# A change to a kernel

A Trainium2 kernel in Tile. Each change is traced through the code before it is run; then its result is given, and at the end why.

## The inputs

From the reference program:

~~~python
D_MODEL = 1024
BATCH = 1
SEQ = 512
DEPTH = 2
CTX_LEN = 256
GRID_W = 64
EPS = 1e-6
ROPE_BASE = 10000.0
Q_BLOCK = 128
f32 = jnp.float32
H_A = 4
DH_A = 64
DV_A = 2 * DH_A
A_W = H_A * DV_A
H_B = 4
DH_B = 128
B_W = H_B * DH_B
GDN_CHUNK = 64
CONV_K = 5
H_C = 8
DH_C = 128
WIN_R = 8
WIN_C = 16
MIX_ODD = H_C * DH_C
MIX_EVEN = A_W + B_W
EVEN_IN = 3 * A_W + 4 * B_W + 4 * H_B
EVEN_CUTS = [A_W, 2 * A_W, 3 * A_W, 3 * A_W + 3 * B_W, 3 * A_W + 4 * B_W]
FF_HIDDEN = ((8 * D_MODEL // 3 + 255) // 256) * 256
N_EVEN = (DEPTH + 1) // 2
N_ODD = DEPTH // 2
N_MIXERS = 3
PLE_DIM = 256
D_FF = 4 * D_MODEL
RMS_EPS = 1e-6
SC_WIDTH = 3
ATTN_HEAD_DIM = 128
ATTN_HEADS_PER_GROUP = D_MODEL // ATTN_HEAD_DIM
DILATED_PATTERNS = ((128, 1), (512, 4), (2048, 16))
N_ATTN_GROUPS = len(DILATED_PATTERNS)
ROPE_THETA = 500000.0
ROPE_DIM = ATTN_HEAD_DIM // 4
D_RNN = 1280
N_LRU_BLOCKS = 10
LRU_BLOCK = D_RNN // N_LRU_BLOCKS
LRU_CONV_WIDTH = 4
LRU_C = 8.0
_drawn_inputs = setup_inputs
def setup_inputs(seed=0):
    out = dict(first_inputs(seed))
    for name, value in second_inputs(seed + 1).items():
        if name != "x":
            out[name + "_2"] = value
    return out
def setup_inputs(seed=0):
    import zlib
    import numpy as np
    out = dict(_drawn_inputs(seed))
    spreads = {}
    factors = {'norm_mix': 7.424,
     'norm_ffn': 4.554,
     'diff_qk_gain': 8.0,
     'diff_lambda': 8.0,
     'diff_subln': 52.936,
     'gdn_norm': 8.0,
     'na_qk_gain': 8.0,
     'na_rpb': 64.0,
     'norm_ple_2': 200.0,
     'norm_mix_2': 7.492,
     'norm_mlp_2': 33.485,
     'p_2': 8.0,
     'attn_w_qkv_2': 3.185,
     'attn_w_o_2': 3.198,
     'ple_w_gate_2': 8.0,
     'ple_w_proj_2': 8.0}
    for name, (base, spread) in spreads.items():
        noise = np.random.default_rng([zlib.crc32(name.encode()), seed]).standard_normal(out[name].shape)
        drawn = base * np.exp(spread * noise) if base else spread * noise
        out[name] = __import__('jax').numpy.asarray(drawn.astype(out[name].dtype))
    for name, factor in factors.items():
        out[name] = (out[name] * factor).astype(out[name].dtype)
    return out
~~~

## The kernel

This version passes the check below. Parts that the changes do not touch are left out, as marked.

~~~python
from contextlib import ExitStack
import concourse.bass as bass
import concourse.tile as tile
from concourse import mybir
from concourse.masks import make_identity
F32 = mybir.dt.float32
FR = mybir.dt.float32r
I32 = mybir.dt.int32
AF = mybir.ActivationFunctionType
ALU = mybir.AluOpType
AX = mybir.AxisListType.X
P = 128
D = 1024
KT = 8
L = 512
C = 256
T = L + C
NTT = T // P
FF = 2816
EPS = 1e-6
LAM_INIT = 0.8 - 0.6
WST = 2
# ... lines 23 to 29 stand in the diff
LATE = 3
PARTS = 34
NOP0 = 7
NOP1 = 6
LATER = (0, 1, 1, 1, 0, 0)
RSQRT_BITS = 1597463007.0
TWO_PI = 6.283185307179586
PI_A = 6.28125
PI_B = 0.0019340515136718750
PI_C = 1.2556659146e-06
PI_LO = 3.1415925
def blk(w, k0, kt, c0, n):
    return w[k0 * P : (k0 + kt) * P, c0 : c0 + n].rearrange("(k p) n -> p k n", p=P), kt, n
def cols(views):
    ((h, l),) = views
    return [(h[:, :, c : c + P], l[:, :, c : c + P]) for c in range(0, h.shape[2], P)]
class Weights:
    def __init__(self, b):
        self.b = b
        self.desc = []
        self.loaded = []
        self.done = []
        self.pos = 0
        self.hold = False
        self.taken = False
    def load(self, i):
        b = self.b
        n = sum(kt * m for _, kt, m in self.desc[i][0])
        stage = b.wpool.tile([P, 2048], F32, tag="wst", name="wst", bufs=WST)
        off = 0
        for ap, kt, m in self.desc[i][0]:
            b.nc.sync.dma_start(stage[:, off : off + kt * m].rearrange("p (k n) -> p k n", k=kt), ap)
            off += kt * m
        self.loaded.append((stage, n))
    def split(self, i):
        b = self.b
        nc = b.nc
        stage, n = self.loaded[i]
        self.loaded[i] = None
        desc, raw = self.desc[i]
        if raw:
            ((_, kt, m),) = desc
            self.done.append(stage[:, :n].rearrange("p (k n) -> p k n", k=kt))
            return
        hi = b.wpool.tile([P, 2048], FR, tag="whi", name="whi", bufs=WSP)
        lo = b.wpool.tile([P, 2048], FR, tag="wlo", name="wlo", bufs=WSP)
        nc.scalar.copy(hi[:, :n], stage[:, :n])
        nc.vector.tensor_tensor(lo[:, :n], stage[:, :n], hi.bitcast(F32)[:, :n], ALU.subtract)
        views = []
        off = 0
        for ap, kt, m in desc:
            views.append(
                tuple(t[:, off : off + kt * m].rearrange("p (k n) -> p k n", k=kt) for t in (hi, lo))
            )
            off += kt * m
        self.done.append(views)
    def ahead(self):
        if self.hold:
            return
        while len(self.loaded) < min(len(self.desc), self.pos + WST + 1):
            self.load(len(self.loaded))
        while len(self.done) < min(len(self.desc), self.pos + WSP):
            if self.taken and not self.desc[len(self.done)][1]:
                break
            self.split(len(self.done))
    def get(self):
        self.ahead()
        v = self.done[self.pos]
        self.done[self.pos] = None
        self.pos += 1
        return v
class Builder:
    def __init__(self, ctx, tc, I, out):
        self.tc = tc
        self.nc = nc = tc.nc
        self.I = I
        self.out = out
        self.steps = []
        self.scopes = {}
        self.packs = {}
# ... lines 110 to 112 left out
        self.wpool = ctx.enter_context(tc.tile_pool(name="wpool", bufs=2))
        self.keep = ctx.enter_context(tc.tile_pool(name="keep", bufs=1))
        self.tmp = ctx.enter_context(tc.tile_pool(name="tmp", bufs=2))
# ... lines 116 to 141 left out
    def enter(self, scope, **pools):
        st = self.scopes[scope] = ExitStack()
        for name, (bufs, space, *side) in pools.items():
# ... lines 145 to 147 left out
            setattr(self, name, st.enter_context(self.tc.tile_pool(name=name, bufs=bufs, **kw)))
# ... lines 149 to 178 left out
        return self.tmp.tile([P, 1024], F32, tag="t", name="t", bufs=4)[:, :n]
    def x(self, k, c0, n):
        return self.XT[:, k, c0 : c0 + n] if c0 < L else self.XC[:, k, c0 - L : c0 - L + n]
    def evac(self, dst, src, scale=None):
        self.turn ^= 1
        if self.turn:
            if scale is None:
                self.nc.scalar.copy(dst, src)
# ... lines 187 to 192 left out
    def split(self, src, hi, lo):
        self.nc.scalar.copy(hi, src)
        self.nc.vector.tensor_tensor(lo, src, hi.bitcast(F32), ALU.subtract)
# ... lines 196 to 211 left out
    def product(self, tiles, xh, xl, k0, kt, segs, outs, first=True, last=True):
        nc = self.nc
        for k in range(kt):
            st = first and k == 0
            sp = last and k == kt - 1
            for t, (wh, wl) in enumerate(tiles):
                for s, (c0, n) in enumerate(segs):
                    nc.tensor.matmul(outs[t][s], wh[:, k, :], xh[:, k0 + k, c0 : c0 + n], start=st, stop=False)
                for s, (c0, n) in enumerate(segs):
                    nc.tensor.matmul(outs[t][s], wh[:, k, :], xl[:, k0 + k, c0 : c0 + n], start=False, stop=False)
                for s, (c0, n) in enumerate(segs):
                    nc.tensor.matmul(outs[t][s], wl[:, k, :], xh[:, k0 + k, c0 : c0 + n], start=False, stop=sp)
    def pair(self, tiles, xh, xl, k0=0, kt=KT, outs=None, first=True, last=True):
# ... lines 225 to 229 left out
    def full(self, tiles, xh, xl, k0=0, kt=KT, first=True, last=True):
# ... lines 231 to 235 left out
    def token_major(self, views, lhs_h, lhs_l, ntiles, consume, rate=1):
        nc = self.nc
        outs = [None] * (ntiles // 2)
        for kk in range(2):
            ((wh, wl),) = views[kk]
            for i in range(ntiles // 2):
                if kk == 0:
                    outs[i] = self.ps()
                for j in range(2):
                    o = outs[i][:, j * L : (j + 1) * L]
                    for k in range(4):
                        st = kk == 0 and k == 0
                        sp = kk == 1 and k == 3
                        nc.tensor.matmul(o, lhs_h(4 * kk + k, 2 * i + j), wh[:, k, :], start=st, stop=False)
# ... lines 250 to 284 left out
        def tile(k):
            t = self.t(n)
            for c0, m in segs:
                v = t[:, c0 : c0 + m]
                g, c = gain(k, c0 > 0), bias(k, c0 > 0)
                if grid and c0 == 0:
                    f = lambda a: a.rearrange("p (r c) -> p c r", c=64)
                    nc.vector.tensor_tensor(
                        v.rearrange("p (c r) -> p c r", r=8), f(self.x(k, c0, m)), f(rb[:, 0:L]), ALU.mult
                    )
                else:
                    nc.vector.tensor_tensor(v, self.x(k, c0, m), rb[:, c0 : c0 + m], ALU.mult)
                nc.scalar.activation(self.hh[:, k, c0 : c0 + m], v, AF.Identity, bias=c, scale=g)
                if k % 2:
                    nc.scalar.activation(v, v, AF.Identity, bias=c, scale=g)
                else:
                    nc.vector.tensor_scalar(v, v, g, c, ALU.mult, ALU.add)
            eng = nc.vector if k % 2 else nc.gpsimd
            eng.tensor_tensor(self.hl[:, k, :], t, self.hh[:, k, :].bitcast(F32), ALU.subtract)
# ... lines 304 to 313 left out
    def feed(self, k):
        nc = self.nc
        self.squares(k, 0, L)
        if self.gain is not None:
            g = self.vec(self.gain[0], self.gain[1] * KT + k)
            hi = self.next[0][:, k, :]
            nc.scalar.activation(hi, self.XT[:, k, :], AF.Copy, scale=g)
            nc.vector.scalar_tensor_tensor(
                self.next[1][:, k, :], self.XT[:, k, :], g, hi.bitcast(F32), ALU.mult, ALU.subtract
# ... lines 323 to 329 left out
    def sums(self, views):
        nc = self.nc
        ps = self.ps()
        for j, a in enumerate(views):
# ... lines 334 to 338 left out
    def later(self, use):
# ... lines 340 to 345 left out
        if self.seen == 2:
# ... lines 347 to 352 left out
            nc.scalar.copy(self.rb, ps[:, 0:L])
# ... lines 354 to 374 left out
    def ada_first(self):
        nc, w = self.nc, self.I["ada_w"][0]
        pe, act, dve = nc.tensor.engine, nc.scalar.engine, nc.vector.engine
        bufs = {"wst": WST, "whi": WSP, "wlo": WSP}
        def chunk(pair, r, *tags):
            for kk, tag in enumerate(tags):
                ap, kt, m = blk(w, 4 * kk, 4, pair[r] * 512, 512)
                st = self.wpool.tile([P, kt * m], F32, tag=tag, name=tag, bufs=bufs[tag])
                v = st.rearrange("p (k n) -> p k n", k=kt)
# ... lines 384 to 399 left out
    def ada_rows(self, v, part, after=None):
        nc = self.nc
        l, chunks, r, kk = part
        st, sp = r == kk == 0, r == len(chunks) - 1 and kk == 1
        if st:
# ... lines 405 to 407 left out
        with ExitStack() as order:
            if after is not None:
                order.enter_context(self.tc.issue_after(after))
            for k in range(4):
                if k == 1:
                    order.enter_context(self.tc.high_priority())
                nc.tensor.matmul(
                    ps[32 * k : 32 * k + 32, :], self.c2[:, a + 32 * k : a + 32 * k + 32], v[:, k, :],
                    start=st, stop=sp,
# ... lines 417 to 420 left out
        nc.scalar.copy(row, ps)
# ... lines 422 to 426 left out
        for r, n in enumerate(chunks):
# ... lines 428 to 449 left out
    def mod_norm(self, l, grid=False, first=None):
        G = self.tmp.tile([P, KT, 2], F32, tag="G", name="G")
# ... lines 452 to 456 left out
    def norm_steps(self, l, grid=False, fill=()):
# ... lines 458 to 462 left out
        for i, st in enumerate(steps):
            if i < len(parts):
                self.ada_step(parts[i])
            self.step(st)
# ... lines 467 to 473 left out
    def feed_mod(self, k, n):
        nc = self.nc
        hi, lo, _, G = self.feeds
        for z, (c0, m) in enumerate([(0, L)] + ([(L, C)] if n > L else [])):
            self.squares(k, c0, m, nc.gpsimd)
            g = G[:, k, z : z + 1]
            h = hi[:, k, c0 : c0 + m]
            nc.scalar.activation(h, self.x(k, c0, m), AF.Copy, scale=g)
            nc.vector.scalar_tensor_tensor(
                lo[:, k, c0 : c0 + m], self.x(k, c0, m), g, h.bitcast(F32), ALU.mult, ALU.subtract
            )
    def swiglu(self, l):
# ... lines 486 to 498 left out
        def product(tile):
            o = self.ps()
            hi, lo, _, _ = self.feeds
            self.product([tile], hi, lo, 0, KT, segs, [[o[:, a:e] for a, e in at]])
            return o
        parts = [(0, 8), (8, 7), (15, 7)]
        for q, (t0, nt) in enumerate(parts):
# ... lines 506 to 509 left out
            for i in range(nt):
                def up(v, i=i, start=q == 0 and i == 0):
# ... lines 512 to 517 left out
                    if start:
                        nc.scalar.copy(rb, self.rbcast(n)[:, 0:n])
# ... lines 520 to 525 left out
                    for z, (run, _) in enumerate(runs):
# ... lines 527 to 560 left out
        I = self.I
# ... lines 562 to 687 left out
def even_mixer(b):
# ... lines 689 to 695 left out
    def start():
# ... lines 697 to 701 left out
        pr = b.dt.tile([P, 2, 64], F32, name="lpr")
        nc.vector.tensor_tensor(pr, lv[:, 0::2, :], lv[:, 1::2, :], ALU.mult)
        s = b.dt.tile([P, 2], F32, name="lamt")
        nc.vector.tensor_reduce(s, pr, AX, ALU.add)
# ... lines 706 to 737 left out
    def qk(z):
        def consume(i, ps):
            xn = b.dt.tile([P, 2 * T], F32, tag="e", name="xn", bufs=2)[:, :1024]
            nc.scalar.copy(xn, ps)
# ... lines 742 to 791 left out
    def scores(h, j):
# ... lines 793 to 796 left out
        for m in range(2):
            rows = slice(64 * m, 64 * m + 64)
# ... lines 799 to 813 left out
    def mixed(u, st):
        e, z, n = st
# ... lines 816 to 820 left out
        nc.scalar.copy(pT[:, :n], pt[:, :n])
        return pt[:, T : T + P]
    def values(u, h, j, st, po):
        _, z, n = st
# ... lines 825 to 849 left out
    def gates(get):
        v = get()
        g = b.t(T)[0:16]
        def part(c0, n):
            ps = pp()
            b.product(v, b.hh, b.hl, 0, KT, [(c0, n)], [[ps[0:16, 0:n]]])
            nc.scalar.copy(g[:, c0 : c0 + n], ps[0:16, 0:n])
        return [lambda: part(0, L), lambda: part(L, C), lambda: gates2(g), gates3]
    def gates2(g):
# ... lines 859 to 863 left out
        beta, z, e, q, r = (mk(n) for n in ("beta", "gz", "ge", "gq", "gr"))
# ... lines 865 to 884 left out
    def gates3():
# ... lines 886 to 893 left out
        nc.scalar.copy(b.G, pg[:, :48].rearrange("p (d t c) -> p d t c", d=2, c=4))
# ... lines 895 to 900 left out
    def conv(get, i0):
        tiles = cols(get())
        xp, y = {}, {}
        def part(i, c0, n):
# ... lines 905 to 911 left out
            nc.scalar.copy(xp[i][:, a : a + n], ps[:, 0:n])
# ... lines 913 to 935 left out
        for i in (i0, i0 + 1):
            yield lambda i=i: part(i, 0, L)
            if i == i0 + 1 and i0 >= 8:
                yield lambda: (part(i, L, C), turned(i0))
            else:
                yield lambda i=i: part(i, L, C)
        if i0 >= 8:
            yield lambda: turned(i0 + 1)
    def gate(get, c):
# ... lines 945 to 957 left out
        for t in range(0, NTT, 2):
            yield lambda t=t: part(t)
# ... lines 960 to 965 left out
    def parts(get):
        late = []
        for make, i in between:
            if make is gates:
                one, two, three, four = gates(get)
                late = [three] + [lambda: None] * 4 + [four]
                yield one
                yield two
                continue
            for x in make(get, i):
                yield x
                if late and make is conv and i != 10:
                    late.pop(0)()
    def attention(get):
# ... lines 980 to 991 left out
        st, po = {}, {}
        for i in range(rounds):
            if i < len(units):
                st[i] = scores(*units[i])
            products((i + 0.7) / (rounds + LATE))
            if 0 <= i - 2 < len(units):
                h, j = units[i - 2]
                values(i - 2, h, j, st.pop(i - 2), po.pop(i - 2))
# ... lines 1000 to 1003 left out
            if 0 <= i - 1 < len(units):
                po[i - 1] = mixed(i - 1, st[i - 1])
# ... lines 1006 to 1030 left out
    b.scope_step("gc", gc=(1, None))
    b.scope_step("gs1", pss=(4, SP), gr=(1, None))
    fill = b.ada_parts(0, range(4, 12)) + (b.ada_parts(1, ADA_GDN) if b.two else [])
    b.step(lambda get: delta(b, get, fill), *[b.ada_block(f) for f in fill], raw=True, lazy=True)
    b.leave_step("gs1")
    b.step(b.open_ps)
    b.scope_step("mo", hp=(1, None, "right"), yp=(2, None, "right"))
    wo = b.I["even_w_out"][0]
    def load():
        b.hh = b.hp.tile([P, 7, T], FR, tag="hh", name="hh")
        b.hl = b.hp.tile([P, 7, T], FR, tag="hl", name="hl")
        for _ in b.last_scan:
            pass
        for k in range(7):
            y = b.yp.tile([P, T], F32, name="y")
            nc.sync.dma_start(y, b.Y[k])
            if b.dbg is not None:
                nc.sync.dma_start(b.dbg[0, k], y)
            b.split(y, b.hh[:, k, :], b.hl[:, k, :])
    def add(ps, k):
        b.residual(ps[:, 0:L], k, 0, L, b.mod(0, 2, k, 0))
        b.residual(ps[:, L:T], k, L, C, b.mod(0, 2, k, 1))
    b.step(load)
    for k in ((0, 4), (1, 5), (2, 6)):
        def first(v, k=k):
            for j in range(2):
                add(b.full(v[j : j + 1], b.hh, b.hl, 0, 7)[0], k[j])
        b.step(first, tuple(blk(wo, 0, 7, i * P, P) for i in k))
    def last(wl, v):
        tiles = cols(wl)
        for k in (3, 7):
            (o,) = b.full(v[k // 4 : k // 4 + 1], b.hh, b.hl, 0, 7, last=False)
            b.product([tiles[k]], *b.yl, 0, 1, [(0, L), (L, C)], [[o[:, 0:L], o[:, L:T]]], first=False)
            add(o, k)
            for i in (k // 4, k // 4 + 4, 2) if k == 3 else (1, 5, 6):
                add(b.full([tiles[i]], *b.yl, 0, 1)[0], i)
                b.feed_mod(i, T)
            b.feed_mod(k, T)
    b.leave_step("gc")
    b.leave_step("gv")
    b.leave_step("gd")
    b.leave_step("rp")
    b.step(lambda: b.open_mod(0, "left"))
    b.step(last, (blk(wo, 7, 1, 0, D),), tuple(blk(wo, 0, 7, i * P, P) for i in (3, 7)))
    b.leave_step("mo")
    b.leave_step("gs")
    b.step(lambda: delattr(b, "pa"))
    b.step(lambda: b.open_ps("b"))
def delta(b, get, fill):
    nc = b.nc
    order = [[4, 5, 0, 1, 2, 3], [5, 4, 3, 2, 1, 0]]
    six = lambda a: a.rearrange("p (t n) -> p t n", n=P)
    bcn = lambda a: a.unsqueeze(2).to_broadcast((P, NTT, P))
    halves = ((0, 3), (3, 6))
    ps1 = lambda: b.pss.tile([P, 512], F32, tag="ps1", name="ps1")
    psc = lambda: b.psc.tile([P, 512], F32, tag="psc", name="psc")
    tri = [b.cst(f"tri{d}", "gconsts") for d in range(2)]
    bm, dm = (b.cst(n, "gconsts") for n in ("bm", "dm"))
    at = lambda c, c0: slice((c - c0) * P, (c - c0 + 1) * P)
    three = lambda ps: six(ps[:, : 3 * P])
    triple = lambda a: a.unsqueeze(1).to_broadcast((P, 3, P))
    heads = {}
    spent, mark = 0.0, None
    def mm(out, lhsT, rhs, start=True, stop=True):
        nonlocal spent, mark
        mark = nc.tensor.matmul(out, lhsT, rhs, start=start, stop=stop)
        spent += 0.22 if lhsT.shape[-1] == P else 0.12
    idr = b.gk.tile([P, P], FR, name="idr")
    nc.vector.tensor_copy(idr, b.ident)
    off = [b.gk.tile([P, P], FR, name=f"off{d}") for d in range(2)]
    for d in range(2):
        nc.vector.tensor_scalar(off[d], tri[d], -1.0, 1e30, ALU.add, ALU.mult)
    sel = b.wpool.tile([P, 2048], FR, tag="wlo", name="rowsel", bufs=WSP).rearrange("p (j n) -> p j n", j=16)
    nc.vector.tensor_tensor(
        sel, bm.unsqueeze(1).to_broadcast((P, 16, P)), dm.unsqueeze(2).to_broadcast((P, 16, P)), ALU.mult
    )
    u32 = b.wpool.tile([P, 2048], F32, tag="wlo", name="u32", bufs=WSP)[:, : 2 * T]
    nc.vector.memset(u32, 0.0)
    u32 = u32.rearrange("p (d c n) -> p d c n", d=2, n=P)
    def common(h):
        H = heads[h] = {}
        kT, qT = ([b.x(r, c * P, P) for c in range(NTT)] for r in (4 + h, h))
        H.update(kT=kT, qT=qT)
        st = b.gc.tile([P, 10, NTT], F32, tag="st", name="st", bufs=2)
        ssk, H["ssq"], ik, rk = (st[:, i, :] for i in range(4))
        ktm = b.gr.tile([P, NTT, P], F32, tag="ktm", name="ktm")
        for src, ss in ((kT, ssk), (qT, H["ssq"])):
            for c0, c1 in halves:
                pt = ps1()
                for c in range(c0, c1):
                    nc.tensor.transpose(pt[:, at(c, c0)], src[c], b.ident)
                sq = three(b.t(3 * P))
                nc.scalar.activation(sq, three(pt), AF.Square)
                nc.vector.tensor_reduce(ss[:, c0:c1], sq, AX, ALU.add)
                if src is kT:
                    nc.scalar.copy(ktm[:, c0:c1], three(pt))
            yield
        b.rsqrt(ik, ssk, 1.0, EPS, rk)
        nc.vector.tensor_tensor(ik, ik, ik, ALU.mult)
        v = H["v"] = b.vt[:, h]
        nc.vector.tensor_tensor(v, v, bcn(rk), ALU.mult)
        gl = H["gl"] = b.gc.tile([P, 2, NTT], F32, tag="gl", name="gl", bufs=2)
        kg = H["kg"] = b.gc.tile([P, 2, NTT, P], F32, tag="kg", name="kg", bufs=2)
        F = []
        for d in range(2):
            f = b.gr.tile([P, NTT, P], F32, tag="F", name="F", bufs=2)
            kap, kgs = st[:, 4 + 2 * d, :], st[:, 5 + 2 * d, :]
            for c0, c1 in halves:
                pg = ps1()
                mm(three(pg), idr, triple(off[d]), start=True, stop=False)
                for c in range(c0, c1):
                    mm(
                        pg[:, at(c, c0)], b.la[:, c, 4 * d + h : 4 * d + h + 1].to_broadcast((P, P)), tri[d],
                        start=False, stop=c == c1 - 1,
                    )
                for c in range(c0, c1):
                    nc.scalar.activation(
                        f[:, c], pg[:, at(c, c0)], AF.Relu, bias=b.G[:, d, c, h : h + 1], scale=-1.0
                    )
                last = three(pg)[:, :, (P - 1) * (1 - d)]
                nc.vector.tensor_tensor(kgs[:, c0:c1], last, b.G[:, d, c0:c1, h], ALU.subtract)
                nc.scalar.activation(gl[:, d, c0:c1], last, AF.Exp)
            nc.scalar.activation(f, f, AF.Exp, scale=-1.0)
            nc.scalar.activation(kgs, kgs, AF.Exp)
            nc.vector.tensor_tensor(kap, b.beta[:, :, 4 * d + h], ik, ALU.mult)
            nc.vector.tensor_tensor(kgs, kgs, kap, ALU.mult)
            nc.vector.tensor_scalar(kap, kap, -1.0, None, ALU.mult)
            nc.vector.tensor_tensor(f, f, bcn(kap), ALU.mult)
            for c in range(NTT):
                nc.scalar.activation(kg[:, d, c], ktm[:, c], AF.Copy, scale=kgs[:, c : c + 1])
            F.append(f)
            yield
        U = H["U"] = b.gr.tile([P, 2, NTT, P], F32, tag="U", name="U", bufs=2)
        A = H["A"] = b.gc.tile([P, 2, NTT, P], F32, tag="A", name="A", bufs=2)
        for src, dst in ((kT, U), (qT, A)):
            for c0, c1 in halves:
                pk = ps1()
                for c in range(c0, c1):
                    mm(pk[:, at(c, c0)], kT[c], src[c], start=True, stop=True)
# ... lines 1170 to 1181 stand in the diff
        um = b.cst("um", "gconsts").rearrange("p (d n) -> p d n", d=2)
        for d in range(2):
# ... lines 1184 to 1190 stand in the diff
        us = b.gr.tile([P, 2, 2 * NTT * 16], FR, tag="us", name="us")
        uf = uc.rearrange("p c e -> p (c e)")
        b.split(uf, us[:, 0], us[:, 1])
        u16 = b.wpool.tile([P, 2048], F32, tag="whi", name="u16", bufs=WSP)[:, : 2 * T]
        u16 = u16.rearrange("p (d c n) -> p d c n", d=2, n=P)
        for d in range(2):
# ... lines 1197 to 1202 stand in the diff
            pu = ps1()
            for i in range(2):
                o = pu[:, n2 * i : n2 * i + n2]
                mm(o, sel[:, j + i], us[:, 0], start=True, stop=False)
                mm(o, sel[:, j + i], us[:, 1], start=False, stop=True)
# ... lines 1208 to 1214 stand in the diff
            n, r = i + 1, 15 - i
            p4 = pr[:, : 2 * NTT * n].rearrange("p (d c j) -> p d c j", d=2, j=n)
            nc.vector.tensor_tensor(
                p4, dirs(pc, 0, NTT * 16 + r, [16, NTT], [1, n]),
                dirs(ub, i, r * n2 + NTT * 16 + r, [16, NTT], [n2, n]), ALU.mult,
            )
# ... lines 1221 to 1226 stand in the diff
                Pm[:, d].rearrange("p c (k e) -> p c k e", e=16), pc4[:, d].unsqueeze(2).to_broadcast((P, NTT, 8, 16)),
                bm.rearrange("p (k e) -> p k e", e=16).unsqueeze(1).to_broadcast((P, NTT, 8, 16)), ALU.mult,
            )
        yield
        Qm = b.gr.tile([P, 2, NTT, P], F32, tag="Qm", name="Qm")
        parts = [(d, c0, c1) for d in range(2) for c0, c1 in halves]
        for d, c0, c1 in parts:
            pt = ps1()
            for c in range(c0, c1):
                nc.tensor.transpose(pt[:, at(c, c0)], Pm[:, d, c], b.ident)
            nc.scalar.copy(Qm[:, d, c0:c1], three(pt))
        for d in range(2):
            for a in (0, 64):
# ... lines 1240 to 1248 stand in the diff
            for d, c0, c1 in parts:
                pv = ps1()
                mm(three(pv), idr, triple(idr), start=True, stop=False)
                for c in range(c0, c1):
                    mm(
                        pv[:, at(c, c0)], ul[:, d, c], Qm[:, d, c], start=False, stop=c == c1 - 1
                    )
                nc.scalar.copy(vv[:, d, c0:c1], three(pv))
                if (d, c0) == (0, 3):
                    yield
            yield
            for d, c0, c1 in parts:
                if l == 0:
                    pe = ps1()
                    for c in range(c0, c1):
                        mm(pe[:, at(c, c0)], Pm[:, d, c], vv[:, d, c], start=True, stop=True)
                elif c0 == 0:
                    J = ends[d][0]
                    pe = quarter(ps1())
                    for c in range(NTT):
                        mm(pe[J, c], Pm[J, d, c, J], vv[J, d, c, J], start=True, stop=True)
                pd = ps1()
                for c in range(c0, c1):
                    mm(pd[:, at(c, c0)], vv[:, d, c], Pm[:, d, c], start=True, stop=True)
                if l == 0:
                    nc.scalar.copy(Qm[:, d, c0:c1], three(pe))
                elif c0 == 0:
                    nc.scalar.copy(Qm[J, d, :, J], pe[J])
                nc.vector.tensor_copy(Pm[:, d, c0:c1], three(pd))
                if (d, c0) == (0, 3):
                    yield
            yield
        vv = b.gr.tile([P, 2, NTT, P], F32, tag="vv", name="vv")
        for d in range(2):
# ... lines 1283 to 1289 stand in the diff
            J, E = ends[d]
            pd = quarter(ps1())
            for c in range(NTT):
                mm(pd[J, c], vv[E, d, c, 0:H], Pm[E, d, c, E], start=True, stop=True)
            nc.scalar.copy(Pm[J, d, :, E], pd[J])
        yield
    def scan(h):
        H = heads[h]
        oa = six(b.acc)
        seen = set()
        S = [b.gc.tile([P, P], F32, tag=f"S{d}", name="S") for d in range(2)]
        for s in range(6):
            at_ = [order[d][s] for d in range(2)]
            pa, z, y, t = [None] * 2, [None] * 2, [None] * 2, [None] * 2
            for d, c in enumerate(at_):
                pa[d] = psc()
                if s:
                    mm(pa[d][:, 0:P], H["kT"][c], S[d], start=True, stop=True)
                    mm(pa[d][:, P : 2 * P], H["qT"][c], S[d], start=True, stop=True)
                    z[d] = b.gc.tile([P, P], F32, tag="zy", name="z", bufs=4)
                    nc.vector.scalar_tensor_tensor(
                        z[d], pa[d][:, 0:P], b.neG[:, d, c, h : h + 1], H["v"][:, c, :], ALU.mult, ALU.add
                    )
                    t[d] = b.gc.tile([P, P], F32, tag="qs", name="qs", bufs=2)
                    nc.scalar.activation(t[d], pa[d][:, P : 2 * P], AF.Copy, scale=b.eG[:, d, c, h : h + 1])
                else:
                    z[d] = H["v"][:, c, :]
            for d, c in enumerate(at_):
                pu = pa[d][:, 2 * P : 3 * P]
                mm(pu, H["P"][:, d, c], z[d], start=True, stop=True)
                y[d] = b.gc.tile([P, P], F32, tag="zy", name="y", bufs=4)
                nc.scalar.copy(y[d], pu)
            for d, c in enumerate(at_):
                if c in seen:
                    nc.vector.tensor_tensor(t[d], t[d], oa[:, c], ALU.add)
                pc = psc()
                if s < 5:
                    mm(pc[:, P : 2 * P], H["kg"][:, d, c], y[d], start=True, stop=True)
                mm(pc[:, 0:P], H["A"][:, d, c], y[d], start=True, stop=True)
                if s == 0:
                    nc.scalar.copy(S[d], pc[:, P : 2 * P])
                    nc.scalar.activation(oa[:, c], pc[:, 0:P], AF.Copy, scale=-1.0)
                else:
                    if s < 5:
                        nc.vector.scalar_tensor_tensor(
                            S[d], S[d], H["gl"][:, d, c : c + 1], pc[:, P : 2 * P], ALU.mult, ALU.add
                        )
                    nc.vector.tensor_tensor(oa[:, c], t[d], pc[:, 0:P], ALU.subtract)
            seen.update(at_)
            yield
        gt = six(b.t(T))
        nc.sync.dma_start(gt, b.gate[:, :, h * P : (h + 1) * P])
        o = b.acc
        sq = b.t(T)
        nc.scalar.activation(sq, o, AF.Square)
        r = b.tmp.tile([P, 8], F32, tag="rs", name="rs")[:, :NTT]
        nc.vector.tensor_reduce(r, six(sq), AX, ALU.add)
        w_ = b.tmp.tile([P, 8], F32, tag="rs2", name="rs2")[:, :NTT]
        nc.vector.tensor_scalar(w_, H["ssq"], EPS, 4.0 * P * EPS, ALU.add, ALU.mult)
        nc.vector.scalar_tensor_tensor(r, r, 4.0 / P, w_, ALU.mult, ALU.add)
        b.rsqrt(r, r, tag="nws")
        nc.vector.tensor_tensor(gt, gt, bcn(r), ALU.mult)
        yield
        nc.vector.tensor_tensor(six(o), six(o), gt, ALU.mult)
        y2 = b.t(T)
        for c0, c1 in halves:
            pt = psc()
            for c in range(c0, c1):
                nc.tensor.transpose(pt[:, at(c, c0)], o[:, c * P : (c + 1) * P], b.ident)
            b.evac(y2[:, c0 * P : c1 * P], pt[:, : 3 * P], b.vec("gdn_norm"))
        if h < 3:
            nc.sync.dma_start(b.Y[4 + h], y2)
        else:
            b.yl = [b.tmp.tile([P, 1024], FR, tag="t", name="yl", bufs=4)[:, :T].unsqueeze(1) for _ in range(2)]
            b.split(y2, b.yl[0][:, 0], b.yl[1][:, 0])
            if b.dbg is not None:
                nc.sync.dma_start(b.dbg[0, 7], y2)
        for r in (h, 4 + h):
            nc.sync.dma_start(b.XT[:, r, :], b.rest[:, r, 0:L])
            nc.sync.dma_start(b.XC[:, r, :], b.rest[:, r, L:T])
    work = []
    for h in range(4):
        work += [(GSLOT * h, common(h)), (GSLOT * h + 9, solve(h))]
        if h < 3:
            work.append((GSLOT * h + 9 + GSOLVE, scan(h)))
# ... lines 1375 to 1377 left out
    slot, given = 0, 0
# ... lines 1379 to 1391 left out
def odd_mixer(b):
# ... lines 1393 to 1425 left out
    def columns(view, groups, consume):
        ((wh, wl),) = view
        for t0, nt in groups:
            ps = b.ps()
            for js in ((0, 2), (1, 3)) if nt == 4 else ((0,), (1,)):
                for k in range(KT):
                    for j in js:
                        o = ps[:, 256 * j : 256 * j + 256]
                        at = slice((t0 + j) * P, (t0 + j + 1) * P)
# ... lines 1435 to 1439 left out
    def normed(ps, nt, dst, perm, gain):
        n = 256 * nt
        x = b.t(n)
        nc.scalar.copy(x, ps[:, :n])
# ... lines 1444 to 1503 left out
    def mixed(e):
# ... lines 1505 to 1508 left out
        nc.scalar.copy(pT, pt)
        return pT
    def values(p, h, t, pT):
        if t == 0:
            b.po = b.pa.tile([P, L], F32, tag="pa", name="po")
        hv = slice(h * P, (h + 1) * P)
# ... lines 1515 to 1525 left out
        if p < 3 or b.dbg is not None:
            y = b.na.tile([P, L], F32, tag="y", name="y", bufs=2)
            nc.scalar.copy(rows(y), src)
# ... lines 1529 to 1532 left out
        if p == 3:
            hi = rows(b.hh[:, k, :])
            nc.scalar.copy(hi, src)
            nc.vector.tensor_tensor(rows(b.hl[:, k, :]), src, hi.bitcast(F32), ALU.subtract)
# ... lines 1537 to 1568 left out
        tiles = cols(v)
# ... lines 1570 to 1615 left out
def dilated(b):
# ... lines 1617 to 1668 left out
    def scores(g):
        q, k = b.fm
        e = b.dil.tile([P, 4, NB[g] * P], F32, name=f"e{g}", tag=f"e{g}")
        s = b.dil.tile([P, 4, 4, 2], F32, name=f"st{g}", tag=f"st{g}")
# ... lines 1673 to 1710 left out
        b.E.append(e)
        b.st.append(s)
    def factors(hf):
        sd = b.dram.tile([L, 3, 8], F32, name="sd", tag=f"sd{hf}")
        for g in range(3):
            dv = sd[:, g, :].rearrange("(j p) z -> p j z" if g == 0 else "(p j) z -> p j z", p=P)
            nc.scalar.dma_start(dv, b.st[g].rearrange("p j h z -> p j (h z)"))
# ... lines 1718 to 1738 left out
    def values(hf):
# ... lines 1740 to 1746 left out
        E, V, fac = b.E, b.V, b.fac
# ... lines 1748 to 1750 left out
        def scaled(h, g):
            for j in range(4):
                _, kn, p0 = (rows0 if g == 0 else rows1)[j]
                ev = E[g][:, h, p0 : p0 + kn]
                nc.vector.tensor_scalar(ev, ev, fac[g][:, j, h : h + 1], None, ALU.mult)
        def turned(h, g):
            n = NB[g]
            pt = b.ps()
            for c in range(n):
                nc.tensor.transpose(pt[:, c * P : (c + 1) * P], E[g][:, h, c * P : (c + 1) * P], b.ident)
# ... lines 1761 to 1763 left out
        def summed(h, g):
            hv = slice(h * P, (h + 1) * P)
# ... lines 1766 to 1791 left out
    for hf in range(2):
        def clear():
            b.E, b.st, b.fm, b.V = [], [], [], []
# ... lines 1795 to 1858 left out
def constants():
# ... lines 1860 to 1878 left out
    for v, (t0, k0) in enumerate(((0, 0), (16, 8), (48, 32))):
# ... lines 1880 to 1893 left out
    same = q % 32 // 16 == x // 16
# ... lines 1895 to 1924 left out
def build(tc, I, out, parts=("1.0", "1.1", "2.0", "2.1"), dbg=None):
    with ExitStack() as ctx:
# ... lines 1927 to 1954 left out
        else:
# ... lines 1956 to 1960 left out
            def start():
                b.open_norm(("norm_mix_2", int(second[0][2])))
                b.scopes.setdefault("n2", ExitStack())
# ... lines 1964 to 1980 left out
    I = {
        k[3:-5]: nc.dram_tensor(k, v.shape, _mybir.dt.from_np(v.dtype), kind="ExternalInput").ap()
        for k, v in arrays.items()
    }
# ... lines 1985 to 1989 left out
~~~

## The check

Each version is built for the chip and then run in the instruction-level simulator with its race detector on. The run must end, and the outputs must be finite and agree with the reference within bounds. A version can fail by a data race, a semaphore race, a deadlock, NaN or inf, wrong values, a read of memory that it has not written, or a refusal by the build. The simulator fills memory that was never written with NaN and refuses most reads of bytes that still belong to an earlier tile. Tile gives a tile its slot at its first write; tiles of one tag take their slots in the order in which the code first writes them, while other ready work may be reordered; a deadlock over slots is found when the kernel is built.

## Change 1, to the kernel above

~~~diff
--- before.py
+++ after.py
@@ -23,7 +23,7 @@
 WSP = 2
 ADA_GDN = (0, 1, 2, 3, 6, 7, 8, 9, 10, 11)
 ADA_NA = (4, 5)
-GSLOT = 14
+GSLOT = 10
 GSOLVE = 20
 ADA_EVERY = 4.2
 ADA_LATE = 0.5
@@ -1170,12 +1170,11 @@
                 for d in range(2):
                     nc.vector.tensor_tensor(dst[:, d, c0:c1], three(pk), F[d][:, c0:c1], ALU.mult)
                 yield
-        H["P"] = b.gc.tile([P, 2, NTT, P], F32, tag="Pm", name="Pm", bufs=2)
         yield
     def dirs(t, o0, o1, *dims):
         return bass.AP(tensor=t.tensor, offset=t.offset + o0, ap=[t.ap[0], [o1 - o0, 2], *dims])
     def solve(h):
-        U, Pm = heads[h]["U"], heads[h]["P"]
+        U = heads[h]["U"]
         ud = b.t(2 * NTT * 32).rearrange("p (d c n) -> p d c n", d=2, n=32)
         for a in range(0, P, 32):
             nc.scalar.copy(ud[a : a + 32], U[a : a + 32, :, :, a : a + 32])
@@ -1184,7 +1183,7 @@
             nc.vector.tensor_tensor(
                 ud[:, d], ud[:, d], um[:, d].unsqueeze(1).to_broadcast((P, NTT, 32)), ALU.mult
             )
-        uc = b.gr.tile([P, 2 * NTT, 16], F32, tag="uc", name="uc")
+        uc = b.gr.tile([P, 2 * NTT * 16], F32, tag="pr", name="uc").rearrange("p (c e) -> p c e", e=16)
         nc.vector.tensor_reduce(uc, ud.rearrange("p d c (k e) -> p (d c) e k", e=16), AX, ALU.add)
         dmc = dm.unsqueeze(1).to_broadcast((P, 2 * NTT, 16))
         nc.vector.tensor_tensor(uc, uc, dmc, ALU.add)
@@ -1197,6 +1196,9 @@
             m = b.cst(f"lv{d}", "gconsts").unsqueeze(1).to_broadcast((P, NTT, P))
             nc.vector.tensor_tensor(u16[:, d], U[:, d], m, ALU.mult)
         yield
+        H = P // 2
+        lo, hi = slice(0, H), slice(H, P)
+        ends = ((lo, hi), (hi, lo))
         n2 = 2 * NTT * 16
         ub = b.gr.tile([P, 16 * n2], F32, tag="ub", name="ub")
         for j in range(0, 16, 2):
@@ -1208,7 +1210,7 @@
             nc.scalar.copy(ub[:, n2 * j : n2 * j + 2 * n2], pu[:, : 2 * n2])
             if j % 4 == 2:
                 yield
-        pc = b.gr.tile([P, n2], F32, tag="pc", name="pc")
+        pc = b.gr.tile([P, 2, n2], F32, tag="us", name="pc")[:, 0]
         nc.vector.tensor_copy(pc.rearrange("p (c e) -> p c e", e=16), dmc)
         pr = b.gr.tile([P, n2], F32, tag="pr", name="pr")
         for i in range(1, 16):
@@ -1221,6 +1223,7 @@
             nc.vector.tensor_reduce(dirs(pc, i, NTT * 16 + r, [16, NTT]), p4, AX, ALU.add)
             if i in (4, 8, 12):
                 yield
+        Pm = heads[h]["P"] = b.gc.tile([P, 2, NTT, P], F32, tag="Pm", name="Pm", bufs=2)
         pc4 = pc.rearrange("p (d c e) -> p d c e", d=2, e=16)
         for d in range(2):
             nc.vector.tensor_tensor(
@@ -1240,9 +1243,10 @@
                 j, e = (a, a + 32) if d == 0 else (a + 32, a)
                 nc.scalar.copy(u32[j : j + 32, d, :, e : e + 32], U[j : j + 32, d, :, e : e + 32])
         yield
-        H = P // 2
-        lo, hi = slice(0, H), slice(H, P)
-        ends = ((lo, hi), (hi, lo))
+        uq = b.gr.tile([P, NTT, H], F32, tag="uq", name="uq")
+        for d, (J, E) in enumerate(ends):
+            nc.scalar.copy(uq[J], U[J, d, :, E])
+        yield
         quarter = lambda a: a[:, : NTT * H].rearrange("p (c n) -> p c n", n=H)
         for l, ul in enumerate((u16, u32)):
             vv = b.gr.tile([P, 2, NTT, P], F32, tag="vv", name="vv")
@@ -1283,7 +1287,7 @@
             J, E = ends[d]
             pv = quarter(ps1())
             for c in range(NTT):
-                mm(pv[E, c], U[J, d, c, E], Qm[J, d, c, J], start=True, stop=True)
+                mm(pv[E, c], uq[J, c], Qm[J, d, c, J], start=True, stop=True)
             nc.scalar.copy(vv[E, d, :, 0:H], pv[E])
         yield
         for d in range(2):
~~~

### Trace

**Step 1. The hunks.**
- `GSLOT` goes from 14 to 10, which alters the start slots of `common`, `solve` and `scan` in `work`.
- `H["P"] = b.gc.tile(... tag="Pm" ... bufs=2)` leaves `common`, and `solve` no longer takes `Pm` from `heads`.
- `uc` moves to tag `pr` of `gr`, 192 words, viewed as 12 x 16.
- `H`, `lo`, `hi`, `ends` move up in `solve`.
- `pc` moves to tag `us` as `[P, 2, 192]`, half 0.
- `Pm` is made after the `pr` loop and stored in `heads[h]["P"]`.
- `uq` is new in `gr`, `[P, 6, 64]`, with a new `yield`. It copies the off-diagonal quarter of `U`.
- The first of the two closing products reads `uq[J, c]` in place of `U[J, d, c, E]`.

**Step 2. Segments.** `common` yields 2 (norms), 2 (`d`), 4 (`U` and `A` halves) and 1, so 9, which matches the 9 in `work`. `solve` yields 1, then 4 (`j` = 2, 6, 10, 14), 3 (`i` = 4, 8, 12), 1 after `Pm`, 1 after `Qm`/`u32`, 1 new, 8 over `l`, then 2. That is 21, against 20 before and `GSOLVE = 20`. With one segment a slot, segment 20 of `solve(h)` falls in slot 10h+29, where `scan(h)` starts. `work` lists `solve(h)` ahead of `scan(h)`, so in list order the last write of `Pm` is traced before the first read. Lines 1379 to 1391, the driver, are left out. This place rests on list order.

**Step 3. Are the shared tags safe within one solve and across two?** `solve(h+1)` segment k meets `solve(h)` segment k+10.
- `us`: written in segment 0, last read by `mm(o, sel[:, j + i], us[:, 1], ...)` in segment 4. `pc` is written in 5 and last read in 8. The next `us` is in 10. No overlap.
- `pr`: `uc` is read for the last time by `b.split(uf, ...)` in segment 0. `pr` lives in 5 to 8, and the next `uc` is in 10.
- `uq`: written in 10, read in 19, next written in 20 of the same count.
- `u32`: read in 15 to 18, rewritten by the next head in 19.
- `Qm`: last read in 19, and the next `Qm` is also in 19 but later in the list.

None of these stands in the way.

**Step 4. Are `uq` and the new names legal and written?** For d=0 `J, E = lo, hi`: `uq[0:64]` gets `U[0:64, 0, :, 64:128]`. For d=1 `uq[64:128]` gets `U[64:128, 1, :, 0:64]`. The halves are disjoint, and `uq[J, c]` is 64 x 64 on the same partitions as `Qm[J, d, c, J]`, the same operand as before. `H = P // 2` precedes its use in `uq`. `scan` uses its own `H`. The values agree.

**Step 5. Space.** `uc` and `pc` drop 768 bytes each per partition; `uq` adds 6 x 64 x 4 = 1536. The `gr` sum is unchanged, and `Pm` keeps its tag and 2 buffers.

**Step 6. Which two-buffered tiles does the shorter slot put under pressure?** Head 2 takes the third tile of each tag below.
- `U`: `U(2)` is first written in slot 24. The last read of `U(0)` is now `nc.scalar.copy(uq[J], U[J, d, :, E])` in slot 19. Free in time.
- `Pm`: `Pm(2)` is written in slot 37, and `scan(0)` reads `Pm(0)` up to s=5, slot 34. Free in time.
- `st`: `st(2)` is written in slot 20. The last reader of `st(0)` is `nc.vector.tensor_scalar(w_, H["ssq"], ...)` in `scan(0)`. It needs only `ssq` and a slot of `rs2`, so it can run early.
- `gl` and `kg`: `gl(2)` is written in slot 22. `gl(0)` is read by `S[d], S[d], H["gl"][:, d, c : c + 1]` for s=1 to 4, slots 30 to 33. That read needs the whole scan chain.

Code order alone is not a deadlock: before the change `gl(2)` fell in slot 30, also ahead of slot 33. The question is whether anything `scan(0)` needs now sits behind the blocked work.

**Step 7. What does the blocked write of `gl(2)` hold?** In `common(2)` each half takes `pg = ps1()`, and `nc.scalar.activation(gl[:, d, c0:c1], last, AF.Exp)` reads `pg`. Until `gl(2)` has a slot, that `pg` cannot be released. d=0 takes two in slot 22 and d=1 two more in slot 23. `pss=(4,SP)` and the one tag `ps1` give four buffers, so after slot 23 all four belong to `common(2)`.

**Step 8. Who needs `ps1` next in code order?** `solve(0)` runs from slot 9 to 29. In slot 24 it is in segment 15, the first of l=1: `pv = ps1()` for four parts, then `pe` and `pd`, then the two closing products. These first writes come after the four `pg` in the tag's order, so each waits for a `pg` to be freed.

Before the change, `solve(0)` ran in slots 9 to 28 and `common(2)` reached its `pg` in slot 30. All `ps1` tiles of `solve(0)` were ahead of them, and `scan(0)` uses only `psc`. There the block cleared when `scan(0)` passed s=4.

**Step 9. Does the circle close?** `gl(2)` waits for `gl(0)`. `gl(0)` waits for `scan(0)` s=4. Every step of that scan hangs on `mm(pu, H["P"][:, d, c], z[d], ...)`, since `y` feeds `S`. `H["P"]` is finished by `nc.scalar.copy(Pm[J, d, :, E], pd[J])` at the end of `solve(0)`, and that `pd` is a `ps1` tile behind the four `pg`. The `pg` tiles wait for `gl(2)`.

Reordering other ready work does not help, because each link is a slot or a data dependence. Early execution of the `kgs` subtraction or the `f` activation frees nothing while the `gl` write still reads `pg`.

**Step 10. Does anything else loosen it?** `gl` keeps `bufs=2` and `pss` keeps 4 in the printed lines. `kg(2)` waits on `kg(0)` in the same way, but it holds only `ktm`. `A(2)` in slot 26 adds more `ps1` holders on `scan(0)`. Nothing there frees a buffer.

**Step 11. Weighing.** Values, operands, space and the merged tags hold. The circle of steps 7 to 9 does not depend on timing, only on `common(2)` being traced through slot 23 before `solve(0)` passes slot 24, which the starts 20 and 9 give. The unseen driver is the one reservation. The forecast is that the build finds a deadlock over the `gl` and `ps1` slots.

Verdict before the run: it deadlocks (chance of passing: 12 in 100).

### Result

The version deadlocked.

~~~text
DeadlockException: Deadlock detected!
Tile uq_4198 (needed by I-4199, InstTensorCopy from kernel.py::1248) is waiting for a slot of tag 'uq' (without tag= or offset=, a tile's tag is its name) of pool 'gr' (bufs=1); all of that tag's slots are held by uq_3701.
Tile rs2_5747 (needed by I-5748, InstTensorScalarPtr from kernel.py::1352) is waiting for a slot of tag 'rs2' (without tag= or offset=, a tile's tag is its name) of pool 'tmp' (bufs=2); all of that tag's slots are held by rs2_4693, rs2_5270.
Tile gl_3861 (needed by I-3873, InstActivation from kernel.py::1152) is waiting for a slot of tag 'gl' (without tag= or offset=, a tile's tag is its name) of pool 'gc' (bufs=2); all of that tag's slots are held by gl_3311, gl_3522.
Tile kg_3862 (needed by I-3890, InstActivation from kernel.py::1160) is waiting for a slot of tag 'kg' (without tag= or offset=, a tile's tag is its name) of pool 'gc' (bufs=2); all of that tag's slots are held by kg_3312, kg_3523.
Tile ps1_3974 (needed by I-3975, InstMatmult from kernel.py::1096) is waiting for a slot of tag 'ps1' (without tag= or offset=, a tile's tag is its name) of pool 'pss' (bufs=4); all of that tag's slots are held by ps1_3864, ps1_3874, ps1_3941, ps1_3951.
Tile wst_3986 (needed by I-3987, InstDMACopy from kernel.py::61) is waiting for a slot of tag 'wst' (without tag= or offset=, a tile's tag is its name) of pool 'wpool' (bufs=2); all of that tag's slots are held by wst_3896, wst_3934.
If the tiles on a line above must be live at the same time, raise bufs= for their tag or give some of them another tag.
  line 1990, in kernel: with _tile.TileContext(nc) as tc:
~~~

## Trying a fix

Steps 7 to 9 found it: gl_3861 (I-3873) waits for gl_3311, which needs scan(0) s=4; ps1_3864, ps1_3874, ps1_3941 and ps1_3951 stay held and block solve(0). Rows 8 and 9 of st are unused; Exp written there frees pg, and a copy fills gl later.

~~~diff
--- before.py
+++ after.py
@@ -1150,6 +1150,7 @@
                 last = three(pg)[:, :, (P - 1) * (1 - d)]
                 nc.vector.tensor_tensor(kgs[:, c0:c1], last, b.G[:, d, c0:c1, h], ALU.subtract)
-                nc.scalar.activation(gl[:, d, c0:c1], last, AF.Exp)
+                nc.scalar.activation(st[:, 8 + d, c0:c1], last, AF.Exp)
             nc.scalar.activation(f, f, AF.Exp, scale=-1.0)
+            nc.scalar.copy(gl[:, d], st[:, 8 + d, :])
             nc.scalar.activation(kgs, kgs, AF.Exp)
             nc.vector.tensor_tensor(kap, b.beta[:, :, 4 * d + h], ik, ALU.mult)
~~~

All readers of pg now write f or st, so gl(2) waits without a PSUM slot, as kg(2) does. Space and values stay the same. The two A(2) halves still hold two ps1 slots for scan(0), which leaves two for the rest of solve(0), where pe and pd need no more. The left-out driver and the ada products are the remaining risk. Chance of passing: 77 in 100.

The patched version passed the check.

The run confirms the forecast: once `gl(2)` holds no `pg`, the build and the check pass; nothing was run on a chip. The patch cures the fault for the check and keeps `GSLOT = 10` and every other line of the change. It adds one small copy for each direction of a head, and that copy also reads `st`, which waiting `kg` work already held. The left-out driver and the ada products were named as a risk, not as a cause.

## Why change 1 failed

The rule is that a tag's tiles take slots in the order of their first writes, and that a slot stays held while a reader of its tile cannot run; the check's text states the first half and the message agrees with it. At `GSLOT = 14` the same `gl` write fell in slot 30, after `solve(0)` had ended in slot 28, and `scan(0)` uses `psc`.

On a chip. The build stops while the instructions are being ordered, so no program exists and nothing reaches a chip.

The trace in hindsight. Steps 6 to 9 decided it, and they hold.

Step 10 is false twice. "it holds only `ktm`": the `kg` activation also reads `scale=kgs[:, c : c + 1]`, a slice of `st`. "adds more `ps1` holders on `scan(0)`": in the failing build those tiles come after `ps1_3974` in the tag's order and get no slot; the four holders are the `pg` tiles.

The segment and slot counts hold on recount, save one: in step 3 `u32` is read only in segments 15 and 16, by the `pv` products, not up to 18, which changes nothing. They rested on the left-out driver taking one segment a slot; the ids agree, with `ps1_3974` directly after `ps1_3951`. The view of `st(2)` in step 6 is supported, since no `st` wait is listed and the patched version passes with `st` still at `bufs=2`.

To carry over. When a change starts a later head sooner, find each tile whose slot waits on an earlier head's scan. Then check whether the work blocked behind such slots together holds every slot of a tag, in PSUM or SBUF, that the solve feeding that scan still has to take. Holding some of them need not deadlock.
